# A change to a kernel

A Trainium2 kernel in raw Bass. Each change is traced through the code before it is run; then its result is given, and at the end why.

## The inputs

From the reference program:

~~~python
D_MODEL = 1024
BATCH = 1
SEQ = 256
DEPTH = 2
N_MIXERS = 2
N_A = (DEPTH + 1) // 2
N_B = DEPTH // 2
EPS = 1e-6
A_HEADS = 4
A_DQK = D_MODEL // 8
A_DV = D_MODEL // 4
A_CHUNK = 64
A_TOK = 2 * A_HEADS * A_DQK + 2 * A_HEADS * A_DV + 2 * A_HEADS
B_HEADS = 16
B_KV_HEADS = 2
B_GROUP = B_HEADS // B_KV_HEADS
B_HD = D_MODEL // 16
B_WINDOW = 128
B_BLOCK = 128
B_TOK = (B_HEADS + 2 * B_KV_HEADS) * B_HD
ROT_DIM = B_HD // 4
ROPE_THETA = 500000.0
N_MEM = 256
M_HEADS = 4
M_HD = D_MODEL // 8
M_Q = M_HEADS * M_HD
A_IN = A_TOK + M_Q
B_IN = B_TOK + M_Q
A_OUT = A_HEADS * A_DV + M_Q
B_OUT = B_HEADS * B_HD + M_Q
D_FF = 256 * ((8 * D_MODEL // 3 + 255) // 256)
DEPTH_2 = 1
CHUNK = 64
SSD_EXPAND = 2
SSD_INNER = SSD_EXPAND * D_MODEL
SSD_HEAD_DIM = 64
SSD_HEADS = SSD_INNER // SSD_HEAD_DIM
SSD_GROUPS = 4
SSD_HPG = SSD_HEADS // SSD_GROUPS
SSD_STATE = 128
SSD_CONV = 4
SSD_XBC = SSD_INNER + 2 * SSD_GROUPS * SSD_STATE
SCONV_DIM = D_MODEL
SCONV_K = 3
def setup_inputs(seed=0):
    out = dict(first_inputs(seed))
    for name, value in second_inputs(seed + 1).items():
        if name != "x":
            out[name + "_2"] = value
    return out
def setup_inputs(seed=0):
    import zlib
    import numpy as np
    out = dict(_drawn_inputs(seed))
    spreads = {}
    factors = {'mem_norm_g': 8.0,
     'ffn2_norm_g': 2.892,
     'xa_q_norm_g': 8.0,
     'xa_k_norm_g': 8.0,
     'a_h_norm_g': 3.782,
     'b_q_norm_g': 8.0,
     'b_k_norm_g': 8.0,
     'b_sinks': 200.0,
     'ssd_conv_b_2': 30.692,
     'norm_mix_w_2': 3.495,
     'd_skip_2': 57.0,
     'ssd_norm_w_2': 41.845,
     'norm_ffn_w_2': 5.353}
    for name, (base, spread) in spreads.items():
        noise = np.random.default_rng([zlib.crc32(name.encode()), seed]).standard_normal(out[name].shape)
        drawn = base * np.exp(spread * noise) if base else spread * noise
        out[name] = __import__('jax').numpy.asarray(drawn.astype(out[name].dtype))
    for name, factor in factors.items():
        out[name] = (out[name] * factor).astype(out[name].dtype)
    return out
~~~

## The kernel

This version passes the check below. Parts that the changes do not touch are left out, as marked.

~~~python
from contextlib import ExitStack
import concourse.bass as bass
import numpy as np
from concourse import mybir
F32 = mybir.dt.float32
F32R = mybir.dt.float32r
I32 = mybir.dt.int32
ALU = mybir.AluOpType
ACT = mybir.ActivationFunctionType
AXX = mybir.AxisListType.X
P = 128
T = 256
D = 1024
DT = D // P
# ... lines 15 to 18 left out
EPS = 1e-6
NEG = -1e30
A_HD, M_HD, B_HD = 128, 128, 64
# ... lines 22 to 25 left out
SETS = {"lnexp": "natural_log_exp_and_others", "silu": "silu_and_others", "exp": "exp_and_others"}
class Count:
    def __init__(self, known):
        self.n, self.known, self.found = 0, known, {}
    def __call__(self, step):
        self.n += 1
        assert step not in self.found, step
        self.found[step] = self.n
        return 1
    def at(self, step):
        return self.known[step] if self.known else 1
# ... lines 37 to 63 left out
def build(nc, a, out, known=None):
# ... lines 65 to 67 left out
    counts = {e: Count((known or {}).get(e)) for e in ("vec", "act", "pe", "pool", "root")}
    vec, act_, pe_, pool_, root_ = (counts[e] for e in ("vec", "act", "pe", "pool", "root"))
    with ExitStack() as ctx:
        def sb(name, shape, dt=F32):
            return ctx.enter_context(nc.sbuf_tensor(name, shape, dt))
        def sem(name):
            return ctx.enter_context(nc.semaphore(name))
        w_raw = sb("w_raw", [P, RING, UNIT])
        w_hi = sb("w_hi", [P, RING, UNIT], F32R)
        w_lo = sb("w_lo", [P, RING, UNIT], F32R)
        x = sb("x", [P, 2, D])
        xg_hi = sb("xg_hi", [P, DT, T], F32R)
        xg_lo = sb("xg_lo", [P, DT, T], F32R)
        y_hi = sb("y_hi", [P, 16, T], F32R)
        y_lo = sb("y_lo", [P, 16, T], F32R)
        rstd = sb("rstd", [P, T])
        r2 = sb("r2", [P, T])
        norms = sb("norms", [P, 12])
# ... lines 86 to 91 stand in the diff
        block_ones = sb("block_ones", [P, P])
        rotate = sb("rotate", [P, P])
        swap = sb("swap", [P, P])
        pair_rows = sb("pair_rows", [P, 32])
        head_rows = sb("head_rows", [P, 4, 4])
        gate_bias = sb("gate_bias", [4, 2])
        sinks = sb("sinks", [P, 16])
        inv_freq = sb("inv_freq", [P, 1])
        gain_qk = sb("gain_qk", [P, 2])
        gain_b = sb("gain_b", [P, 2])
        rope = sb("rope", [P, 2, T])
        small = sb("small", [P, 64])
        mem_k = sb("mem_k", [P, 4, T])
        mem_v = sb("mem_v", [P, 2, 512])
        scr = sb("scr", [P, 14336])
        ps = ctx.enter_context(nc.psum_tensor("ps", [P, 8, 512], F32))
        STAT = 7
        def KB(at, size):
            return scr[:, int(at * 256):int((at + size) * 256)]
# ... lines 111 to 114 left out
        sq_out = tiles(KB(0, 8), D)
        gate_s, h_s = tiles(KB(8, 2)), tiles(KB(10, 2))
        memin = tiles(KB(24, 8), D)
        fin_gain, x_gain, yout = KB(12, 4), tiles(KB(16, 8), D), tiles(KB(24, 8), D)
        w_landed = [sem(f"w_landed{s}") for s in range(RING)]
        w_rounded = sem("w_rounded")
        w_split = sem("w_split")
        w_used = sem("w_used")
        drained = [sem(f"drained{b}") for b in range(RING)]
        loaded = sem("loaded")
        gain_loaded = sem("gain_loaded")
        x_loaded, mem_loaded = sem("x_loaded"), sem("mem_loaded")
        stored = sem("stored")
        acc_ready = sem("acc_ready")
        turned = sem("turned")
        fin_loaded = sem("fin_loaded")
# ... lines 131 to 137 stand in the diff
            v = w.rearrange("(k p) c -> p k c", p=P)[:, :, bass.ds(c, 256)]
# ... lines 139 to 177 left out
        N_SMALL = sum(P // v[1].shape[1] for v in vec_rows[1:]) + 8
# ... lines 179 to 181 left out
        PHASES = [("mem", "mem", None), ("ffn0", "ffn0", None), ("mixa", "mix0", 0.5), ("ffn1", "ffn1", 1.0),
                  ("ffn2", "ffn2", 0.5), ("mixb", "mix1", 0.5), ("ffn3", "ffn3", 1.0), ("ssd", "ssd", 0.5),
                  ("ffn4", "ffn4", 0.5),
                  ("final", "final", 1.0)]
        MIXES = [p[0] for p in PHASES if not p[0].startswith("ffn")]
        LAST = ([p[0] for p in PHASES if p[0].startswith("ffn")] or [""])[-1]
        norm_of = {p[0]: (n, p[1], p[2]) for n, p in enumerate(PHASES)}
# ... lines 189 to 191 left out
        def turn_bank(n, k):
# ... lines 193 to 197 left out
            return (4 + (U[{"ssd": "dt"}.get(name, name)] + 2) % RING, STAT)[k // 2 % 2]
# ... lines 199 to 204 left out
        a_vt, a_v = tiles(KB(8, 8)), tiles(KB(16, 8), D)
# ... lines 206 to 214 left out
        m_stat, m_sum, m_inv, m_r, m_v, m_t = (small[:, 8 * k:8 * k + 8] for k in range(1, 7))
# ... lines 216 to 218 left out
        b_sqk, b_rv, b_ry, b_rt = (KB(at, 1) for at in (12, 13, 14, 15))
# ... lines 220 to 227 left out
        b_stat = sb("b_stat", [P, 5, 16, 2])
        b_r = sb("b_r", [P, 2, 16])
        b_rvt = small[:, 0:64]
# ... lines 231 to 237 left out
        select = sb("select", [32, 32], F32R)
# ... lines 239 to 243 left out
        g_v, g_y, g_t = KB(48, 2), KB(50, 2), KB(52, 2)
# ... lines 245 to 267 left out
        def wide(ap, n=2):
            return ap.unsqueeze(1).broadcast_to([ap.shape[0], n, ap.shape[1]])
        block = ctx.enter_context(nc.Block())
        @block.sync
        def _(sp):
            sp.dma_start(memin, a["mem"][0].rearrange("(k p) d -> p k d", p=P)).then_inc(mem_loaded, 16)
            sp.wait_ge(pool_done, pool_.at("rows 0"))
            sp.dma_start(rows[0:8, 0, :], vec_rows[0][1]).then_inc(gain_loaded, 16)
            def load(u, src, i=0, split_cols=False):
# ... lines 277 to 281 left out
                for j, part in enumerate(src):
                    if split_cols:
                        dst = raw.rearrange("p (k c) -> p k c", k=4)[:, :, 256 * j:256 * j + 256]
                    else:
                        dst = raw[:, 1024 * j:1024 * j + 1024].rearrange("p (k c) -> p k c", k=part.shape[1])
# ... lines 287 to 304 left out
            def small_inputs():
                for at, ap, n, tile in vec_rows[1:]:
                    w = ap.shape[1]
# ... lines 308 to 322 left out
            def mixa():
                for j, c in enumerate([A_GATES] + [256 * k for k in range(12)][:4] + [D + 256 * k for k in range(4)]
                                      + [A_TOK, A_TOK + 256] + [2 * D + 256 * k for k in range(4)]):
# ... lines 326 to 328 left out
            def mixb():
                for j, c in enumerate([B_TOK, B_TOK + 256, D] + [256 * k for k in range(4)]):
# ... lines 331 to 333 left out
            def ssd():
# ... lines 335 to 346 left out
                for j in range(4):
                    for k in range(2):
                        load(U["aproj"] + 2 * j + k, g_src(a["w_ssd_proj_2"][0][D * k:D * k + D], 256 * j))
# ... lines 350 to 356 left out
            for name, _, _ in PHASES:
                if name.startswith("ffn"):
                    ffn(int(name[3:]))
                elif name != "final":
# ... lines 361 to 369 left out
        @block.gpsimd
# ... lines 371 to 376 stand in the diff
                               pattern=[[-1, P]], channel_multiplier=1).then_inc(pool_done, pool_("ident"))
            def fill(dst, name, steps):
                pool.memset(dst, 0.0).then_inc(pool_done, pool_(name + " 0"))
                for j, (view, value, base, pattern, compare) in enumerate(steps):
                    pool.wait_ge(pool_done, pool_.at(f"{name} {j}"))
                    pool.affine_select(out=view, in_=view, compare_op=compare, fill=value, base=base, pattern=pattern,
                                       channel_multiplier=-pattern[0][0] // abs(pattern[0][0])).then_inc(pool_done, pool_(f"{name} {j + 1}"))
# ... lines 384 to 389 left out
            fill(rotate[:, :], "rotate", [s for j in (0, B_HD) for s in (
                (rotate[:, j:j + 8], -1.0, -j - 8, [[-1, 8]], ALU.not_equal),
# ... lines 392 to 397 stand in the diff
                    for j, o in enumerate((0, 2 * P)):
# ... lines 399 to 409 stand in the diff
                    pool.tensor_tensor(xt, xt, wide(rope[:, 0, :], n), ALU.mult).then_inc(pool_done, pool_(f"B cos {j}"))
# ... lines 411 to 416 stand in the diff
                    pool.wait_ge(vec_done, vec.at(f"S CB {h // 8}"))
                    pool.tensor_tensor(s_e[:, h % 6], s_e[:, h % 6], s_cb[:, h // 8], ALU.mult).then_inc(pool_done, pool_(f"S s {h}"))
            def gate(c):
                q, t0 = 2 * (c % 2), conv_tile(c)
                pool.wait_ge(act_done, act_.at(f"S th {c}"))
                pool.tensor_scalar(s_in[:, q:q + 2], s_in[:, q:q + 2], 1.0, None, ALU.add).then_inc(pool_done, pool_(f"S th {c}"))
                pool.wait_ge(pool_done, pool_.at(f"S th {c}"))
                pool.tensor_tensor(s_x[:, t0:t0 + 2], s_in[:, q:q + 2], s_cv[:, q:q + 2], ALU.mult).then_inc(pool_done, pool_(f"S x {c}"))
            def ssd():
                def squares(i):
# ... lines 427 to 430 left out
                    pool.tensor_tensor(s_zsq[:, i % 2], z[:, 0], z[:, 1], ALU.add).then_inc(pool_done, pool_(f"S zsq {i}"))
                for c in range(21):
# ... lines 433 to 435 left out
                        gate(c)
# ... lines 437 to 444 stand in the diff
            def round_(u, i=0):
# ... lines 446 to 453 left out
            def high(n, gain, half_):
                for k in range(4 * half_, 4 * half_ + 4):
                    act.wait_ge(turned, 2 * n + half_ + 1)
                    act.activation(normed_of(n)[0][:, k], block_of(n, k), ACT.Identity, scale=col(gain, k)).then_inc(xh_ready, 1)
            def square(n, tt):
# ... lines 459 to 464 left out
                act.activation(sq_out[:, tt], (x if n else memin)[:, tt], ACT.Square, accum_out=ssq[:, tt:tt + 1]).then_inc(squared, 1)
            def norm(n, gain, u):
                round_(u + 1)
                high(n, gain, 0)
                round_(u + 2)
# ... lines 470 to 485 stand in the diff
                    for tt in range(2):
                        square(n, tt)
                    round_(u + 2)
# ... lines 489 to 497 stand in the diff
                    act.activation(gate_s[:, 0], ps[:, 4, 0:256], ACT.Silu, scale=rcol[:, 0:1]).then_inc(ffn_silu, 1)
                    act.wait_ge(w_used, g + 2 + 6 * it)
                    act.activation(gate_s[:, 1], ps[:, 5, 0:256], ACT.Silu, scale=rcol[:, 1:2]).then_inc(ffn_silu, 1)
# ... lines 501 to 503 left out
                def step(g, i, p, it=0, first=False):
# ... lines 505 to 508 left out
                    silu(g, i, it)
                    round_(g + 4, it)
                    hidden_high(i, p)
# ... lines 512 to 518 stand in the diff
                    act.wait_ge(vec_done, vec.at("sine 0"))
                    for j in range(2):
# ... lines 521 to 529 left out
            def mem(n, gain):
# ... lines 531 to 533 left out
                round_(u + 1)
                high(n, gain, 1)
# ... lines 536 to 542 stand in the diff
                for j in range(2):
                    evacuated(u + j)
# ... lines 545 to 548 left out
            def query_squares(tag, u, xq, xsq, layer):
                for j in range(2):
# ... lines 551 to 553 left out
                    act.activation(q, q, ACT.Identity, scale=gain_qk[:, layer:layer + 1]).then_inc(act_done, act_(f"{tag} xq {j}"))
            def mem_exps(tag, p):
                act.wait_ge(vec_done, vec.at(f"{tag} m -max"))
                for h in range(4):
                    for tt in range(2):
                        c = 2 * h + tt
                        act.activation(p[:, c], ps[:, h, tt * T:tt * T + T], ACT.Exp, scale=m_r[:, c:c + 1], bias=m_stat[:, c:c + 1],
# ... lines 561 to 566 left out
            def mem_high(tag, base):
                act.wait_ge(pe_done, pe_.at(f"{tag} m o"))
                act.activation(y_hi[:, 8:12], tiles(ps[:, base:base + 2, :].rearrange("p a b -> p (a b)")),
# ... lines 570 to 577 stand in the diff
                act.wait_ge(vec_done, vec.at("A -abs"))
# ... lines 579 to 583 left out
                act.activation(g[:, GE], g[:, GE], ACT.Exp, scale=-1.0).then_inc(act_done, act_("A em"))
# ... lines 585 to 595 left out
                for j in range(2):
                    act.wait_ge(pe_done, pe_.at(f"A rden {j}"))
                    act.activation(a_rden[:, 2 * j:2 * j + 2], tiles(ps[:, STAT, :]), ACT.Copy).then_inc(act_done, act_(f"A rden {j}"))
# ... lines 599 to 606 left out
                for h in range(4):
                    act.wait_ge(vec_done, vec.at(f"A h {h}"))
# ... lines 609 to 616 stand in the diff
                    evacuated(u + 11 + j)
                    act.activation(a_o[:, 2 * j:2 * j + 2], a_o[:, 2 * j:2 * j + 2], ACT.Tanh,
                                   scale=0.5).then_inc(act_done, act_(f"A tanh {j}"))
# ... lines 620 to 624 left out
                mem_exps("A", p_a)
# ... lines 626 to 636 left out
                for j in range(4, 7):
# ... lines 638 to 645 stand in the diff
                    q = b_x[:, t0:t0 + w]
                    evacuated(u + 2 + j)
                    act.activation(tiles(b_sq[:, j - 1] if j else b_sqk), q, ACT.Square).then_inc(act_done, act_(f"B sq {j}"))
                    if j:
                        act.activation(q, q, ACT.Identity, scale=gain_b[:, 0:1]).then_inc(act_done, act_(f"B n {j}"))
                round_(u + 4)
# ... lines 652 to 660 stand in the diff
                mem_turned("B", pt_b, 0)
                square(2)
                act.wait_ge(pe_done, pe_.at("B k v"))
                act.activation(b_v[:, :], tiles(ps[:, STAT, 0:T], P), ACT.Copy).then_inc(act_done, act_("B v"))
                act.activation(b_kx, ps[:, STAT, T:], ACT.Copy).then_inc(act_done, act_("B kx"))
                round_(v + 1)
                mem_high("B", 0)
# ... lines 668 to 674 stand in the diff
                        for blk, (lo, hi) in enumerate(BLOCKS):
                            s = b_s[:, h % 8, lo:hi]
                            act.activation(s, s, ACT.Exp, scale=b_r[:, blk, h:h + 1], bias=b_stat[:, 1, h, blk:blk + 1],
# ... lines 678 to 684 left out
                def high_(b):
                    act.wait_ge(pe_done, pe_.at(f"B o {b}"))
                    act.activation(y_hi[:, 2 * b:2 * b + 2], tiles(ps[:, STAT, :]), ACT.Copy).then_inc(act_done, act_(f"B hi {b}"))
# ... lines 688 to 701 left out
                turned_(3)
# ... lines 703 to 710 stand in the diff
                act.wait_ge(vec_done, vec.at("S -abs"))
# ... lines 712 to 714 left out
                act.preload_act_table_set(SETS["exp"])
                def tap(c):
                    q = 2 * (c % 2)
                    evacuated(U["bc"] + c)
                    for t in range(2):
                        if c > 1:
                            act.wait_ge(pool_done, pool_.at(f"S x {c - 2}"))
                        act.activation(s_cv[:, q + t], s_in[:, q + t], ACT.Identity, scale=col("conv_w3", conv_tile(c) + t),
                                       bias=col("conv_b", conv_tile(c) + t)).then_inc(act_done, act_(f"S tap {c} {t}"))
                def tanh(c):
                    q = 2 * (c % 2)
                    act.wait_ge(vec_done, vec.at(f"S tap0 {c} 1"))
                    act.activation(s_in[:, q:q + 2], s_cv[:, q:q + 2], ACT.Tanh, scale=0.5).then_inc(act_done, act_(f"S th {c}"))
# ... lines 728 to 736 left out
                for c in range(28):
# ... lines 738 to 745 left out
                    if 13 <= c < 21:
# ... lines 747 to 749 left out
                        act.activation(s_zth[:, q], s_z[:, q], ACT.Tanh, scale=0.5).then_inc(act_done, act_(f"S zth {i}"))
                        z_square(i)
# ... lines 752 to 758 stand in the diff
                    if c == 24:
# ... lines 760 to 772 left out
                for j in range(4):
# ... lines 774 to 780 left out
                    for t in range(2):
                        act.activation(tiles(sc_v[:, q])[:, t], tiles(sc_prod[:, q])[:, t], ACT.Identity,
                                       scale=col("sconv_w2", 2 * j + t)).then_inc(act_done, act_(f"S stap {j} {t}"))
# ... lines 784 to 790 left out
            def branch_gate(g, name, j):
                evacuated(U[name] + j)
                act.activation(g, g, ACT.Tanh, scale=0.5).then_inc(act_done, act_(f"S {name} {j}"))
# ... lines 794 to 802 left out
            for name, gain, _ in PHASES:
                n = norm_of[name][0]
                if name.startswith("ffn"):
                    ffn(int(name[3:]), n, gain)
                elif name != "final":
                    {"mem": mem, "mixa": mixa, "mixb": mixb, "ssd": ssd}[name](n, gain)
            n = norm_of["final"][0]
# ... lines 810 to 823 stand in the diff
                s = u % RING
# ... lines 825 to 843 left out
            def norm(n, gain, factor, u):
# ... lines 845 to 850 left out
                split(u + 2)
# ... lines 852 to 865 stand in the diff
                dve.scalar_tensor_tensor(out=t, in0=t, scalar=-0.5, in1=v, op0=ALU.mult,
                                         op1=ALU.mult).then_inc(rs_vec, 1)
                yield
                dve.wait_ge(rs_vec, 4 * k + 3)
                dve.scalar_tensor_tensor(out=result, in0=t, scalar=1.5, in1=y, op0=ALU.add,
                                         op1=ALU.mult).then_inc(rs_vec, 1)
# ... lines 872 to 878 stand in the diff
                dve.tensor_copy(rstd[:, :], ps[:, STAT, 0:T]).then_inc(vec_done, vec(f"rstd {n}"))
                dve.wait_ge(vec_done, vec.at(f"rstd {n}"))
            def evac(dst, u, i=0, scale=1.0, r=None):
                dve.wait_ge(w_used, u + 1 + 6 * i)
                dve.scalar_tensor_tensor(out=dst, in0=tiles(ps[:, bank(u), :]), scalar=scale, in1=wide(rstd[:, :] if r is None else r),
                                         op0=ALU.mult, op1=ALU.mult).then_inc(drained[u % RING], 1)
            def ffn(f, n, gain, factor):
                u = U[f"ffn{f}"]
                if f:
                    norm(n, gain, factor, u)
# ... lines 889 to 892 left out
                def product(i):
                    for tt in range(2):
                        dve.wait_ge(ffn_silu, 2 * (NI * nth[f] + i) + tt + 1)
                        dve.scalar_tensor_tensor(out=h_s[:, tt], in0=ps[:, 4 + tt, 256:512], scalar=rcol[:, tt:tt + 1], in1=gate_s[:, tt],
# ... lines 897 to 953 left out
                split(u + 5)
# ... lines 955 to 961 stand in the diff
                    dve.scalar_tensor_tensor(out=gain_qk[:, l:l + 1], in0=col(f"xa_q{l}"), scalar=M_HD ** -0.5,
                                             in1=col(f"xa_k{l}"), op0=ALU.mult, op1=ALU.mult).then_inc(vec_done, vec(f"gain_qk {l}"))
                dve.tensor_scalar(gain_b[:, 0:1], col("b_q"), B_HD ** -0.5, None, ALU.mult).then_inc(vec_done, vec("gain_b"))
# ... lines 965 to 968 left out
            def rope_angles():
# ... lines 970 to 975 left out
                for j, shift in ((1, 0.0), (0, 0.25)):
# ... lines 977 to 982 left out
                    yield
# ... lines 984 to 992 left out
                    yield
                    dve.tensor_scalar(rope[:, j], rope[:, j], shift * two_pi, np.pi - 1e-6, ALU.add, ALU.min).then_inc(vec_done, vec(f"shifted {j}"))
                    dve.wait_ge(vec_done, vec.at(f"shifted {j}"))
                    dve.tensor_scalar(rope[:, j], rope[:, j], 1e-6 - np.pi, None, ALU.max).then_inc(vec_done, vec(f"sine {j}"))
# ... lines 997 to 1003 stand in the diff
                    dve.tensor_reduce(m_stat[:, 2 * h:2 * h + 2], tiles(ps[:, h, :]), AXX, ALU.max).then_inc(vec_done, vec(f"{tag} m max {h}"))
                dve.wait_ge(vec_done, vec.at(f"{tag} m max 3"))
                dve.scalar_tensor_tensor(out=m_stat, in0=m_stat, scalar=-1.0, in1=m_r, op0=ALU.mult,
# ... lines 1007 to 1017 left out
            def mixa(n, gain, factor):
                u, v = U["mixa"], U["mixa_out"]
                norm(n, gain, factor, u)
# ... lines 1021 to 1025 left out
                evac(a_q[:, 0:2], u + 1, scale=A_HD ** -0.5)
# ... lines 1027 to 1033 left out
                evac(a_q[:, 2:4], u + 2, scale=A_HD ** -0.5)
# ... lines 1035 to 1053 left out
                dve.tensor_copy(u_col, ps[:, STAT, 0:8]).then_inc(vec_done, vec("A u_col"))
                evac(a_vt[:, 0:2], u + 5)
                split(u + 8)
                for h in range(4):
                    dve.wait_ge(pe_done, pe_.at(f"A s {h}"))
                    dve.wait_ge(pool_done, pool_.at(f"A e {h} 1"))
# ... lines 1060 to 1066 left out
                dve.scalar_tensor_tensor(out=g[:, GL], in0=ps[0:4, STAT, 0:T], scalar=-1.0, in1=g[:, GE], op0=ALU.mult,
                                         op1=ALU.max).then_inc(vec_done, vec("A -den"))
                dve.wait_ge(vec_done, vec.at("A -den"))
                dve.tensor_tensor(g[:, GL], ps[0:4, STAT, 0:T], g[:, GL], ALU.max).then_inc(vec_done, vec("A den"))
# ... lines 1071 to 1083 left out
                evac(a_o[:, 0:2], u + 11)
# ... lines 1085 to 1091 stand in the diff
                for k in range(8):
                    dve.scalar_tensor_tensor(out=a_h[:, k], in0=a_h[:, k], scalar=col("h_norm", k), in1=tiles(KB(28, 4))[:, k // 2],
                                             op0=ALU.mult, op1=ALU.mult).then_inc(vec_done, vec(f"A hn {k}"))
                def gated(j):
                    dve.wait_ge(pool_done, pool_.at(f"A gate {j}"))
# ... lines 1097 to 1116 left out
            def mixb(n, gain, factor):
                u, v = U["mixb"], U["mixb_out"]
                norm(n, gain, factor, u)
                token_row(n)
                split(u + 3)
                def sine(j):
                    t0, w = B_STEPS[j]
                    dve.wait_ge(pe_done, pe_.at(f"B rot {j}"))
                    if j > 1:
                        dve.wait_ge(pool_done, pool_.at(f"B x {j - 2}"))
# ... lines 1127 to 1134 left out
                def maxima(b):
# ... lines 1136 to 1140 left out
                    r = b_r[:, :, 4 * b:4 * b + 4].rearrange("p b h -> p h b")
# ... lines 1142 to 1160 left out
                def low_(b):
                    dve.wait_ge(act_done, act_.at(f"B hi {b}"))
                    dve.tensor_tensor(y_lo[:, 2 * b:2 * b + 2], tiles(ps[:, STAT, :]), y_hi[:, 2 * b:2 * b + 2].bitcast(F32),
# ... lines 1164 to 1169 left out
                query_root("B")
# ... lines 1171 to 1177 stand in the diff
                mem_probs("B", p_b)
# ... lines 1179 to 1190 left out
                dve.wait_ge(pe_done, pe_.at("B qsum"))
# ... lines 1192 to 1198 stand in the diff
                probs(0)
# ... lines 1200 to 1215 left out
            def ssd(n, gain, factor):
                u = U["dt"]
                norm(n, gain, factor, u)
# ... lines 1219 to 1248 left out
                def evac_conv(c):
                    q = 2 * (c % 2)
                    if c > 1:
                        dve.wait_ge(pool_done, pool_.at(f"S x {c - 2}"))
# ... lines 1253 to 1265 left out
                def times_dt(j):
                    dve.wait_ge(pe_done, pe_.at(f"S xT {j}"))
                    for tt in range(2):
                        dst = s_xdt[:, tt, 256 * j:256 * j + 256].rearrange("p (h e) -> p h e", e=64)
                        dtc = dt_col[:, 32 * tt + 4 * j:32 * tt + 4 * j + 4].unsqueeze(2).broadcast_to([P, 4, 64])
                        dve.tensor_tensor(dst, ps[:, STAT, tt * T:tt * T + T].rearrange("p (h e) -> p h e", e=64), dtc,
# ... lines 1272 to 1287 left out
                def gate_z(i):
# ... lines 1289 to 1291 left out
                                             op1=ALU.mult).then_inc(vec_done, vec(f"S z {i}"))
# ... lines 1293 to 1301 stand in the diff
                                                 op0=ALU.mult, op1=ALU.mult).then_inc(vec_done, vec(f"S yn {k}"))
# ... lines 1303 to 1306 left out
                for c in range(28):
# ... lines 1308 to 1311 left out
                    if c == 4:
                        dve.wait_ge(pe_done, pe_.at("S cols"))
                        dve.tensor_copy(dt_col, ps[:, STAT, 0:64]).then_inc(vec_done, vec("S dt_col"))
                        dve.tensor_copy(bias_col, ps[:, STAT, 64:160]).then_inc(vec_done, vec("S bias_col"))
# ... lines 1316 to 1327 left out
                        skip(c - 11)
# ... lines 1329 to 1335 stand in the diff
                        lows(range(0, 4))
# ... lines 1337 to 1346 left out
                    elif c < 20:
                        dve.wait_ge(pool_done, pool_.at(f"S zsq {c - 14}" if c > 13 else f"S x {c - 2}"))
# ... lines 1349 to 1351 left out
                    else:
                        dve.wait_ge(pool_done, pool_.at("S zsq 7"))
# ... lines 1354 to 1431 left out
            dve.tensor_copy(cols[:, 0, 0:8], ps[:, STAT, 0:8]).then_inc(vec_done, vec("mem gain"))
            for name, gain, factor in PHASES:
                n = norm_of[name][0]
                if name.startswith("ffn"):
                    ffn(int(name[3:]), n, gain, factor)
                elif name != "final":
                    {"mem": mem, "mixa": mixa, "mixb": mixb, "ssd": ssd}[name](n, gain, factor)
            n, gain, factor = norm_of["final"]
# ... lines 1440 to 1445 left out
                dve.tensor_tensor(x_gain[:, tt, f], x[:, tt, f], fin_gain[:, f], ALU.mult).then_inc(vec_done, vec(f"x gain {j}"))
# ... lines 1447 to 1453 stand in the diff
                                  ALU.mult).then_inc(vec_done, vec(f"out {tt}"))
        @block.tensor
        def _(pe):
# ... lines 1457 to 1468 left out
            def g_unit(u, i=0, X=None, kt0=0, offs=(0, P), into=None, norm=None, opens=True, ready=None):
# ... lines 1470 to 1475 left out
                if norm is not None:
                    order = [(n, off, k) for h in range(2) for n, off in enumerate(offs) for k in range(4 * h, 4 * h + 4)]
                for n, off, k in order:
                    if norm is not None and n == 0:
                        if k == 4:
                            turn(norm, 2)
                            turn(norm, 3)
                        pe.wait_ge(xl_ready, 8 * norm + k + 1)
# ... lines 1484 to 1488 left out
            def gate_up(u, half_, it=0, norm=None, first=None):
                s = u % RING
                pe.wait_ge(w_split, u + 1 + 6 * it)
                for tt in range(2):
                    if first is not None:
                        pe.wait_ge(ffn_h, first + tt)
                    for k in range(4):
                        kt = 4 * half_ + k
                        if norm is not None and tt == 0:
                            pe.wait_ge(xl_ready, 8 * norm + kt + 1)
# ... lines 1499 to 1502 left out
                    if norm is not None and norm > 1 and half_ == 0 and tt == 0:
                        turn(norm, 2)
                        turn(norm, 3)
                last.then_inc(w_used, 1)
            def d_unit(u, it=0, Y=None, y0=0, start=False, norm=None, hidden=None):
# ... lines 1508 to 1510 left out
                for j, (tt, h) in enumerate(QUARTERS):
                    tok = slice(tt * P, tt * P + P)
                    for k in range(2):
                        last = row_passes(quarter(tt, h), yh[:, y0 + k, tok], yl[:, y0 + k, tok], s, k * D + 512 * h,
                                          start and k == 0, k == 1)
                    if norm is not None and j < 3:
                        last.then_inc(acc_ready, 1)
                    if norm is not None and norm < len(PHASES) - 1 and j in (1, 2):
                        turn(norm, j - 1)
# ... lines 1520 to 1530 left out
            def token_row(n):
                pe.wait_ge(rs_vec, root_.at(f"norm {n}") + 3)
                for tt in range(2):
                    last = pe.matmul(ps[:, STAT, tt * P:tt * P + P], rcol[:, tt:tt + 1].broadcast_to([P, P]), ident[:, :], start=True, stop=True)
                last.then_inc(stat_done, 1)
            def ffn(f, n):
# ... lines 1537 to 1540 left out
                gate_up(u, 0, norm=n)
                if f == 0:
                    mem_values(u - 2)
                gate_up(u + 1, 1, norm=n)
# ... lines 1545 to 1626 left out
            def mixa(n):
# ... lines 1628 to 1687 left out
                pe.wait_ge(rs_vec, root_.at("A heads"))
# ... lines 1689 to 1705 left out
            def mixb(n):
# ... lines 1707 to 1717 left out
                def scores(b):
                    pe.wait_ge(pool_done, pool_.at(f"B x {b + 1}"))
                    if b == 0:
                        pe.wait_ge(act_done, act_.at("B kx"))
                    for h in range(4 * b, 4 * b + 4):
# ... lines 1723 to 1725 left out
                        keys = b_x[half_, 8] if h // 8 == e else b_kx[half_, :]
# ... lines 1727 to 1729 left out
                        pe.matmul(o[:, P:384], q[:, P:], keys, start=True, stop=True).then_inc(pe_done, pe_(f"B s {h}"))
# ... lines 1731 to 1773 left out
                pe.matmul(ps[:, STAT, T:], block_ones[:, :], b_sqk, start=True, stop=True).then_inc(pe_done, pe_("B sum"))
# ... lines 1775 to 1780 left out
                pe.wait_ge(pool_done, pool_.at("B x 0"))
                for kt in range(2):
                    pe.transpose(ps[:, STAT, kt * P:kt * P + P], b_x[:, 9, kt * P:kt * P + P], ident[:, :])
                pe.matmul(ps[:, STAT, T:], swap[:, :], b_x[:, 8], start=True, stop=True).then_inc(pe_done, pe_("B k v"))
# ... lines 1785 to 1813 left out
            def ssd(n):
# ... lines 1815 to 1820 left out
                def products(half_):
                    pe.wait_ge(pool_done, pool_.at(f"S x {2 + half_}"))
# ... lines 1823 to 1826 left out
                def x_turned(j):
                    pe.wait_ge(pool_done, pool_.at(f"S x {j + 4}"))
# ... lines 1829 to 1842 left out
                def scan(j):
# ... lines 1844 to 1848 left out
                    for h in range(4 * j, 4 * j + 4):
                        pe.wait_ge(pool_done, pool_.at(f"S s {h}"))
# ... lines 1851 to 1856 left out
                def z_sum(i):
# ... lines 1858 to 1861 left out
                    pe.wait_ge(pool_done, pool_.at(f"S zsq {i}"))
# ... lines 1863 to 1897 left out
            pe.wait_ge(pool_done, pool_.at("ident"))
            pe.wait_ge(gain_loaded, 16)
            pe.transpose(ps[:, STAT, 0:8], rows[0:8, 0, :], ident[0:8, 0:8]).then_inc(pe_done, pe_("mem gain"))
# ... lines 1901 to 1929 left out
~~~

## The check

Each version is built for the chip and then run in the instruction-level simulator with its race detector on. The run must end, and the outputs must be finite and agree with the reference within bounds. A version can fail by a data race, a semaphore race, a deadlock, NaN or inf, wrong values, a read of memory that it has not written, or a refusal by the build. The simulator fills memory that was never written with NaN and refuses most reads of bytes that still belong to an earlier tile. The race detector takes semaphore waits and drains, with what follows from them, as order. Queue order serves between TensorE's matmuls and transposes, except in the row-tile case below; on another engine it does not order a compute instruction's write after an earlier compute instruction's read, whatever the distance. It also counts as data races, when nothing orders them, two engines on one PSUM bank and 32-partition quadrant, reads included; two matmuls from different row tiles of one tiling mode into one bank and quadrant; and two Pool instructions in which different Q7 cores both read or both write the same 16 partitions, the cores being counted from each operand's start partition. A wait on an engine's compute instruction covers its earlier compute instructions. Most reads of SBUF or PSUM bytes last written under another tensor's name are refused, padding included.

## Change 1, to the kernel above

~~~diff
--- before.py
+++ after.py
@@ -86,6 +86,7 @@
         ssq, rn_v, rn_y, rn_t, rcol = norms[:, 0:4], norms[:, 4:6], norms[:, 6:8], norms[:, 8:10], norms[:, 10:12]
         ident = sb("ident", [P, P])
         ones = sb("ones", [P, P])
+        neg_half = sb("neg_half", [P, 32])
         cols = sb("cols", [P, 3, P])
         mask = sb("mask", [P, 384])
         window = sb("window", [P, 384])
@@ -131,7 +132,7 @@
         x_new = sem("x_new")
         xh_ready, xl_ready = sem("xh_ready"), sem("xl_ready")
         squared, stat_done = sem("squared"), sem("stat_done")
-        rs_vec, rs_act = sem("rs_vec"), sem("rs_act")
+        rs_vec, rs_act, rs_pool = sem("rs_vec"), sem("rs_act"), sem("rs_pool")
         ffn_gu, ffn_silu, ffn_h, ffn_ht, ffn_hh, ffn_hl = (sem(n) for n in ("ffn_gu", "ffn_silu", "ffn_h", "ffn_ht", "ffn_hh", "ffn_hl"))
         vec_done, act_done, pe_done, pool_done = (sem(n) for n in ("vec_done", "act_done", "pe_done", "pool_done"))
         def g_src(w, c):
@@ -371,6 +372,7 @@
         def _(pool):
             pool.memset(rows[:, :, :], 0.0).then_inc(pool_done, pool_("rows 0"))
             pool.memset(ones[:, :], 1.0).then_inc(pool_done, pool_("ones"))
+            pool.memset(neg_half[:, :], -0.5).then_inc(pool_done, pool_("neg_half"))
             pool.memset(ident[:, :], 0.0).then_inc(pool_done, pool_("ident 0"))
             pool.wait_ge(pool_done, pool_.at("ident 0"))
             pool.affine_select(out=ident[:, :], in_=ident[:, :], compare_op=ALU.not_equal, fill=1.0, base=0,
@@ -392,6 +394,10 @@
                 (rotate[:, j + 8:j + 16], 1.0, -j, [[-1, 8]], ALU.not_equal))])
             fill(swap[:, :], "swap", [(swap[:, 0:64], 1.0, -64, [[-1, 64]], ALU.not_equal),
                                       (swap[:, 64:P], 1.0, 0, [[-1, 64]], ALU.not_equal)])
+            def root(name, y, v):
+                pool.wait_ge(pool_done, pool_.at("neg_half"))
+                pool.wait_ge(rs_vec, root_.at(name))
+                pool.tensor_tensor(y, v, neg_half[:, 0:v.shape[1]], ALU.pow).then_inc(rs_pool, 1)
             def mixa():
                 for h in range(4):
                     pool.wait_ge(act_done, act_.at(f"A e {h}"))
@@ -399,11 +405,13 @@
                         blk = a_e[:, h, o:o + P]
                         pool.affine_select(out=blk, in_=blk, compare_op=ALU.is_ge, fill=0.0, base=0, pattern=[[1, P]],
                                            channel_multiplier=-1).then_inc(pool_done, pool_(f"A e {h} {j}"))
+                root("A query", m_r, m_v)
                 for j in range(4):
                     pool.wait_ge(act_done, act_.at(f"A tanh {j}"))
                     og = a_o[:, 2 * j:2 * j + 2]
                     pool.tensor_scalar(og, og, 0.5, 0.5, ALU.mult, ALU.add).then_inc(pool_done, pool_(f"A gate {j}"))
             def mixb():
+                root("B query", m_r, m_v)
                 for j, (t0, n) in enumerate(B_STEPS):
                     xt = b_x[:, t0:t0 + n]
                     pool.wait_ge(pe_done, pe_.at(f"B rot {j}"))
@@ -411,6 +419,7 @@
                     pool.wait_ge(vec_done, vec.at(f"B sin {j}"))
                     pool.wait_ge(pool_done, pool_.at(f"B cos {j}"))
                     pool.tensor_tensor(xt, xt, tiles(b_rot[:, j % 2])[:, 0:n], ALU.add).then_inc(pool_done, pool_(f"B x {j}"))
+                root("B queries", b_r[:, :, :].rearrange("p a b -> p (a b)"), b_rvt[:, 0:32])
             def weigh(j):
                 for h in range(4 * j, 4 * j + 4):
                     pool.wait_ge(act_done, act_.at(f"S e {h}"))
@@ -437,8 +446,10 @@
                     if c > 12:
                         squares(c - 13)
             for name, _, _ in PHASES[:-1]:
+                root(f"norm {norm_of[name][0]}", rn_y, rn_v)
                 if name in ("mixa", "mixb", "ssd"):
                     {"mixa": mixa, "mixb": mixb, "ssd": ssd}[name]()
+            root("final", rn_y, rn_v)
         @block.scalar
         def _(act):
             roots = [0]
@@ -470,16 +481,19 @@
                 square(n, 0)
                 high(n, gain, 1)
                 square(n, 1)
-            def root(y, v):
+            def rooted(name):
+                act.wait_ge(rs_vec, root_.at(name) + 3)
+            def root(y, v, name):
                 k = roots[0]
                 roots[0] += 1
                 act.preload_act_table_set(SETS["lnexp"])
-                act.wait_ge(rs_vec, 4 * k + 1)
+                act.wait_ge(rs_vec, root_.at(name))
                 act.activation(y, v, ACT.Ln).then_inc(rs_act, 1)
                 act.wait_ge(rs_act, 2 * k + 1)
                 act.activation(y, y, ACT.Exp, scale=-0.5).then_inc(rs_act, 1)
             def ffn(f, n, gain):
                 u = U[f"ffn{f}"]
+                act.preload_act_table_set(SETS["silu"])
                 if f:
                     norm(n, gain, u)
                 else:
@@ -489,9 +503,7 @@
                     for j in range(2):
                         act.wait_ge(pe_done, pe_.at("M v"))
                         act.activation(mem_v[:, j], ps[:, 2 + j, :], ACT.Copy).then_inc(act_done, act_(f"M v {j}"))
-                root(rn_y, rn_v)
-                act.preload_act_table_set(SETS["silu"])
-                act.wait_ge(rs_vec, root_.at(f"norm {n}") + 3)
+                rooted(f"norm {n}")
                 round_(u + 3)
                 def silu(g, i, it=0):
                     act.wait_ge(ffn_gu, NI * nth[f] + i + 1)
@@ -512,7 +524,7 @@
                 silu(u, 0)
                 step(u + 2, 1, 1, first=True)
                 if f == 0:
-                    root(KB(48, 4), KB(44, 4))
+                    root(KB(48, 4), KB(44, 4), "keys")
                     act.preload_act_table_set(SETS["silu"])
                 step(u + 5, 2, 0)
                 if f == 1:
@@ -536,7 +548,6 @@
                 for tt in range(2):
                     square(n, tt)
                 round_(u + 2)
-                root(rn_y, rn_v)
                 round_(u + 3)
                 for half_ in range(2):
                     high(n + 1, PHASES[1][1], half_)
@@ -570,8 +581,8 @@
                                ACT.Copy).then_inc(act_done, act_(f"{tag} m hi"))
             def mixa(n, gain):
                 u, v = U["mixa"], U["mixa_out"]
+                act.preload_act_table_set(SETS["lnexp"])
                 norm(n, gain, u)
-                root(rn_y, rn_v)
                 round_(u + 3)
                 round_(u + 4)
                 g = a_rows[0:4]
@@ -609,8 +620,7 @@
                     act.activation(a_hsq[:, 2 * h:2 * h + 2], a_h[:, 2 * h:2 * h + 2],
                                    ACT.Square).then_inc(act_done, act_(f"A hsq {h}"))
                 round_(u + 14)
-                root(m_r, m_v)
-                root(KB(28, 4), KB(24, 4))
+                root(KB(28, 4), KB(24, 4), "A heads")
                 act.preload_act_table_set(SETS["exp"])
                 round_(u + 15)
                 def tanh(j):
@@ -638,8 +648,8 @@
                     round_(v + j)
             def mixb(n, gain):
                 u, v = U["mixb"], U["mixb_out"]
+                act.preload_act_table_set(SETS["lnexp"])
                 norm(n, gain, u)
-                root(rn_y, rn_v)
                 round_(u + 3)
                 def square(j):
                     t0, w = B_STEPS[j]
@@ -652,9 +662,8 @@
                 query_squares("B", u, xq_b, xsq_b, 1)
                 round_(u + 5)
                 square(0)
-                root(m_r, m_v)
                 round_(u + 6)
-                root(b_ry, b_rv)
+                root(b_ry, b_rv, "B keys")
                 mem_exps("B", p_b)
                 square(1)
                 round_(v)
@@ -668,7 +677,6 @@
                 square(3)
                 round_(v + 2)
                 square(4)
-                root(b_r[:, :, :].rearrange("p a b -> p (a b)"), b_rvt[:, 0:32])
                 def exps(b):
                     act.wait_ge(vec_done, vec.at(f"B sink {b}"))
                     for h in range(4 * b, 4 * b + 4):
@@ -703,8 +711,8 @@
                 high_(3)
             def ssd(n, gain):
                 u = U["dt"]
+                act.preload_act_table_set(SETS["lnexp"])
                 norm(n, gain, u)
-                root(rn_y, rn_v)
                 round_(u + 3)
                 round_(u + 4)
                 act.activation(a_log, a_log, ACT.Exp).then_inc(act_done, act_("S a"))
@@ -752,7 +760,7 @@
                     if 21 <= c < 25:
                         branch_gate(s_gate[:, c - 21], "ga", c - 21)
                     if c in (19, 23):
-                        root(g_y, g_v)
+                        root(g_y, g_v, f"groups {c}")
                         act.preload_act_table_set(SETS["exp"])
                     if c == 21:
                         high_tiles(range(0, 8))
@@ -810,14 +818,13 @@
             for j, (tt, h) in enumerate(QUARTERS):
                 act.wait_ge(x_new, 4 * (n - 2) + j + 1)
                 act.activation(sq_out[:, tt, 512 * h:512 * h + 512], x[:, tt, 512 * h:512 * h + 512], ACT.Square, accum_out=ssq[:, j:j + 1]).then_inc(squared, 1)
-            root(rn_y, rn_v)
             for tt in range(2):
-                act.wait_ge(rs_vec, 4 * roots[0])
+                rooted("final")
                 act.wait_ge(vec_done, vec.at(f"x gain {2 + tt}"))
                 act.activation(yout[:, tt, 512:], x_gain[:, tt, 512:], ACT.Identity, scale=rcol[:, tt:tt + 1]).then_inc(act_done, act_(f"out {2 + tt}"))
         @block.vector
         def _(dve):
-            roots = [0]
+            roots, by_act, by_pool = [0], [0], [0]
             def split(u, i=0):
                 if isinstance(i, int) and u + 6 * i >= NU:
                     return
@@ -852,14 +859,18 @@
             def root(*args, **kw):
                 for _ in root_steps(*args, **kw):
                     pass
-            def root_steps(result, stat, v, y, t, scale, eps=EPS, name=None):
+            def root_steps(name, result, stat, v, y, t, scale, eps=EPS, pool=False):
                 k = roots[0]
                 roots[0] += 1
-                if name:
-                    root_.found[name] = 4 * k + 1
+                root_.found[name] = 4 * k + 1
                 dve.tensor_scalar(v, stat, scale, eps, ALU.mult, ALU.add).then_inc(rs_vec, 1)
                 yield
-                dve.wait_ge(rs_act, 2 * k + 2)
+                if pool:
+                    by_pool[0] += 1
+                    dve.wait_ge(rs_pool, by_pool[0])
+                else:
+                    by_act[0] += 1
+                    dve.wait_ge(rs_act, 2 * by_act[0])
                 dve.tensor_tensor(t, y, y, ALU.mult).then_inc(rs_vec, 1)
                 yield
                 dve.wait_ge(rs_vec, 4 * k + 2)
@@ -872,7 +883,7 @@
                 dve.wait_ge(rs_vec, 4 * k + 4)
             def token_root(n):
                 dve.wait_ge(squared, 2 * n + 2)
-                root(rcol, ssq[:, 0:2], rn_v, rn_y, rn_t, 1.0 / D, name=f"norm {n}")
+                root(f"norm {n}", rcol, ssq[:, 0:2], rn_v, rn_y, rn_t, 1.0 / D, pool=True)
             def token_row(n):
                 token_root(n)
                 dve.wait_ge(stat_done, MIXES.index(PHASES[n][0]) + 1)
@@ -955,7 +966,7 @@
             def mem_keys():
                 r = KB(48, 4)
                 dve.wait_ge(vec_done, vec.at("M ksum"))
-                yield from root_steps(r, KB(44, 4), KB(44, 4), r, KB(52, 4), 1.0 / M_HD)
+                yield from root_steps("keys", r, KB(44, 4), KB(44, 4), r, KB(52, 4), 1.0 / M_HD)
                 dve.tensor_tensor(mem_k[:, :], mem_k[:, :], tiles(r), ALU.mult).then_inc(vec_done, vec("mem_k"))
             def gains():
                 for l in range(2):
@@ -997,7 +1008,7 @@
                     yield
             def query_root(tag):
                 dve.wait_ge(pe_done, pe_.at(f"{tag} xsum"))
-                root(m_r, ps[:, STAT, 0:8], m_v, m_r, m_t, 1.0 / M_HD)
+                root(f"{tag} query", m_r, ps[:, STAT, 0:8], m_v, m_r, m_t, 1.0 / M_HD, pool=True)
             def mem_max(tag):
                 for h in range(4):
                     dve.wait_ge(pe_done, pe_.at(f"{tag} m s {h}"))
@@ -1085,7 +1096,7 @@
                 split(u + 14)
                 query_root("A")
                 dve.wait_ge(pe_done, pe_.at("A hsum"))
-                root(KB(28, 4), ps[:, 0:2, :].rearrange("p a b -> p (a b)"), KB(24, 4), KB(28, 4), KB(32, 4), 1.0 / T, name="A heads")
+                root("A heads", KB(28, 4), ps[:, 0:2, :].rearrange("p a b -> p (a b)"), KB(24, 4), KB(28, 4), KB(32, 4), 1.0 / T)
                 evac(a_o[:, 2:4], u + 12)
                 split(u + 15)
                 mem_max("A")
@@ -1171,7 +1182,7 @@
                 evac(b_x[:, 0:2], u + 3)
                 mem_max("B")
                 dve.wait_ge(pe_done, pe_.at("B sum"))
-                root(b_ry, ps[:, STAT, T:], b_rv, b_ry, b_rt, 1.0 / B_HD)
+                root("B keys", b_ry, ps[:, STAT, T:], b_rv, b_ry, b_rt, 1.0 / B_HD)
                 dve.scalar_tensor_tensor(out=b_x[:, 8], in0=b_x[:, 8], scalar=col("b_k"), in1=b_ry, op0=ALU.mult,
                                          op1=ALU.mult).then_inc(vec_done, vec("B n 0"))
                 split(u + 6)
@@ -1192,7 +1203,7 @@
                 dve.tensor_copy(b_rows, ps[0:16, STAT, 0:T]).then_inc(vec_done, vec("B qsum"))
                 dve.wait_ge(pe_done, pe_.at("B qcol"))
                 q_v, q_t = b_rvt[:, 0:32], b_rvt[:, 32:64]
-                root(b_r[:, :, :].rearrange("p a b -> p (a b)"), ps[:, STAT, T:T + 32], q_v, b_r[:, :, :].rearrange("p a b -> p (a b)"), q_t, 1.0 / B_HD)
+                root("B queries", b_r[:, :, :].rearrange("p a b -> p (a b)"), ps[:, STAT, T:T + 32], q_v, b_r[:, :, :].rearrange("p a b -> p (a b)"), q_t, 1.0 / B_HD, pool=True)
                 maxima(0)
                 split(v + 2)
                 window_scores(1)
@@ -1293,9 +1304,10 @@
                     dve.wait_ge(vec_done, vec.at(f"S z {i}"))
                     dve.wait_ge(vec_done, vec.at(f"S y {2 * i + 1}"))
                     dve.tensor_tensor(s_x[:, 2 * i:2 * i + 2], s_x[:, 2 * i:2 * i + 2], z, ALU.mult).then_inc(vec_done, vec(f"S yz {i}"))
-                def group_root(i):
+                def group_root(c):
+                    i = (c - 19) // 4
                     dve.wait_ge(pe_done, pe_.at(f"S zsum {4 * i + 3}"))
-                    root(g_y, ps[:, STAT if i == 0 else 1, :], g_v, g_y, g_t, 1.0 / 512, 4 * EPS)
+                    root(f"groups {c}", g_y, ps[:, STAT if i == 0 else 1, :], g_v, g_y, g_t, 1.0 / 512, 4 * EPS)
                 def normed(ks):
                     for k in ks:
                         dve.scalar_tensor_tensor(out=s_x[:, k], in0=s_x[:, k], scalar=col("ssd_norm", k), in1=tiles(g_y)[:, k // 4 % 2],
@@ -1329,7 +1341,7 @@
                     if 13 <= c < 21:
                         gate_z(c - 13)
                     if c in (19, 23):
-                        group_root((c - 19) // 4)
+                        group_root(c)
                     if c == 21:
                         normed(range(0, 8))
                     if c == 22:
@@ -1447,7 +1459,7 @@
             dve.wait_ge(squared, 2 * n + 4)
             dve.tensor_tensor(ssq[:, 0:2], ssq[:, 0:2], ssq[:, 2:4], ALU.add).then_inc(vec_done, vec("ssq"))
             dve.wait_ge(vec_done, vec.at("ssq"))
-            root(rcol, ssq[:, 0:2], rn_v, rn_y, rn_t, 1.0 / D)
+            root("final", rcol, ssq[:, 0:2], rn_v, rn_y, rn_t, 1.0 / D, pool=True)
             for tt in range(2):
                 dve.wait_ge(vec_done, vec.at(f"x gain {tt}"))
                 dve.tensor_scalar(yout[:, tt, 0:512], x_gain[:, tt, 0:512], rcol[:, tt:tt + 1], None,
~~~

### Trace

1. Inventory, in diff order.
- New SBUF tensor `neg_half` [P, 32], new semaphore `rs_pool`, and a Pool memset of -0.5 that counts on `pool_done`.
- New Pool `root(name, y, v)`: waits `neg_half` and `rs_vec`, computes `pow`, increments `rs_pool`.
- Pool calls: `A query` after the `A e` selects, `B query` before the B steps, `B queries` after them, `norm n` at each phase head, `final` at the end.
- ScalarE: `rooted`, a named `root`, table preloads moved to phase heads, and the roots for norms, `m_r`, `b_r` and final removed.
- VectorE: `by_act` and `by_pool` counters, names for all roots, `pool=True` on the norms, both queries, `B queries` and final; `group_root` now takes c.

2. Operands of the Pool instruction. `pool.tensor_tensor(y, v, neg_half[:, 0:v.shape[1]], ALU.pow)` takes widths 2 for `rn_v`, 8 for `m_v`, 32 for `b_rvt[:, 0:32]`. The output `b_r[:, :, :].rearrange("p a b -> p (a b)")` is [P, 2·16] = 32 columns. `neg_half` has 32 columns, so no slice overruns. Everything is fp32 SBUF; the PSUM input of the statistic stays on VectorE in `dve.tensor_scalar(v, stat, ...)`, so GpSimd never touches PSUM. All operands start at partition 0, so each Q7 core keeps to its own 16 partitions. The Trainium skill does not say whether GpSimd takes `pow` between two tensors; that remains a small risk.

3. Value. v = stat·scale + eps is positive, since the statistics are sums of squares. v^-0.5 equals the former exp(-0.5·ln v). The following `t = y*y`, `-0.5*t*v`, `(t+1.5)*y` is one Newton step and refines either seed. No NaN arises.

4. First write of `neg_half`. The memset increments `pool_done`, and `pool.wait_ge(pool_done, pool_.at("neg_half"))` precedes every use, which covers the read even between consecutive Pool instructions. Adding a counted step shifts later pool counts, but the other engines use `pool_.at(name)`, so they follow.

5. Does `rs_pool` match by order? Phases: mem 0, ffn0 1, mixa 2, ffn1 3, ffn2 4, mixb 5, ffn3 6, ssd 7, ffn4 8, final 9. Pool emits norm 0, 1, 2, A query, norm 3, 4, 5, B query, B queries, norm 6, 7, 8, final: 13 increments. VectorE calls its pool roots as norm 0, 1, 2, then `query_root("A")`, norms 3, 4, 5, `query_root("B")`, B queries, norms 6, 7, 8, final. The first wait is 1, the A query wait is 4, B queries is 9, and final is 13. Each matches. The bodies of `mem` and part of `ffn` on VectorE are left out; the removed ScalarE roots show one norm root in each.

6. Does `rs_act` match? ScalarE roots left: keys, A heads, B keys, groups 19, groups 23. VectorE's non-pool roots are the same five in that order. Root 0 gives 2 increments against wait `2 * by_act[0]` = 2; the middle one (B keys) gives 6 against 6; the last gives 10 against 10. ScalarE's own `2 * k + 1` stays right because `roots[0]` counts only its own roots. `rs_vec` retains four increments per root in VectorE order, and named `root_.at(name)` gives 4k+1. In `final`, `rooted` waits 4k+4, the former `4 * roots[0]`.

7. Names: does `group_root(c)` map properly? c=19 gives i=0, bank STAT, `S zsum 3`; c=23 gives i=1, bank 1, `S zsum 7`. ScalarE uses `f"groups {c}"` with the same values. Keys, A heads and B keys agree too.

8. Deadlock in mixa? Pool does the selects `A e h j`, then waits for A query, then the gates. VectorE waits `A e {h} 1` before `query_root("A")`, which Pool has already supplied. The gates wait on ScalarE tanh, which follows the A heads root; that in turn follows A query on VectorE. Nothing before A query needs a gate, so the chain moves.

9. Deadlock in mixb? Pool waits for B query before `B x 0`. On VectorE `query_root("B")` precedes `evac(b_x[:, 0:2], u + 3)` and the key normalization `B n 0`, so no B x is needed earlier. B queries comes on Pool after every `B x j`, and each needs `B sin j` from VectorE. If `sine(4)` came after `root("B queries"...)` the two would wait on each other. The deciding calls lie in left-out lines around 1179 to 1190 and 1200 to 1215. `B qsum` needs all squares, which need all evacuations, and VectorE waits for `B qsum` before this root. That permits early sines without proving them. This is the main open liveness risk.

10. Data order of the pool roots. VectorE writes v with increment 4k+1, and Pool waits exactly that before reading v. VectorE rewrites `rn_v` only after it waited `rs_pool` of that root. Pool overwrites `rn_y` at the next root after 4k+1, which covers VectorE's earlier last read of y. For `m_r` in mixb, the ScalarE reads in mixa precede the later `squared` increments, which VectorE awaits in `token_root`, and Pool follows VectorE. That closes the WAR.

11. `b_r` is read by ScalarE `exps`, which waits `B sink {b}`, a VectorE step after the root. `q_t` = small 32:64 overlaps `m_r` and `m_v`. The `mem_exps` reads come before square 1 on ScalarE, and `B qsum` depends on the squares, so VectorE's write is ordered.

12. What did the lost `rs_act` waits cover? In the norm, ScalarE's last step before the removed root is `square(n, 1)`, and VectorE still waits `squared >= 2n+2`. In ffn0 the `M v` copies read banks 2 and 3 after the squares. Products and down matmuls need `ffn_silu`, which ScalarE issues later than those copies, so accumulation into banks 2 and 3 follows. In mixa, `A hsum` covers the `A hsq` squares before VectorE writes `KB(24, 4)`; the y and t buffers `KB(28, 4)` and `KB(32, 4)` follow the remaining A heads handshake.

13. Lost ScalarE waits on `rs_vec`: the ffn keeps `rooted(f"norm {n}")` before `scale=rcol`. Mixes reach their scaled data through `evacuated` or vec waits. Round steps have code left out.

14. ffn preloads silu, and norm uses only Copy, Square and Identity, which are filler functions. B exps still run under lnexp as loaded by the B keys root. The keys root reloads silu afterwards.

15. Space. `turn_bank` picks 4 + (..) % RING beside STAT=7, suggesting RING 3; with UNIT 2048 the weights are 73,728 bytes. Printed tensors then add to 209,356 bytes before hidden ones, against about 212,992. The growth is 128 bytes. The total cannot be formed, so overflow is possible but not indicated.

16. Weighing. Counts, names, values and buffer order all hold. No fault is certain. Remaining risks rank as a refusal (`pow` on Pool, or space), then the hidden position of `sine(4)`. The riskiest new access is Pool's write of `b_r` and read of `b_rvt`, closed by `pool.wait_ge(rs_vec, root_.at(name))` and `dve.wait_ge(rs_pool, by_pool[0])`. The forecast is a pass.

Verdict before the run: it passes the check (chance of passing: 80 in 100).

### Result

The version passed the check. It also gave the right result on a Trainium2 chip.

## Why change 1 passed

A near version was refused by the build:

~~~text
AssertionError: tensor_scalar on nc.gpsimd: op0=add and op1=pow must each be one of bypass, add, subtract, mult, max, min, is_equal, is_gt, is_ge, is_le, is_lt, the Pool engine's TENSOR_SCALAR op set (neuron-cc: NCC_IXCG966 "Instruction engine check failed (Pool)"; a bit-vector op pair is a Vector-engine-only form there, NCC_IBIR766). not_equal and the bit-vector ops run on nc.vector.tensor_scalar; divide, pow, mod and abs_max on neither engine's tensor_scalar
  line 1935, in program: return nc, build(nc, a, out, known)
  line 370, in build: @block.gpsimd
  line 446, in _: root(f"norm {norm_of[name][0]}", rn_y, rn_v)
[cut]
~~~

From that version to this one:

~~~diff
--- before.py
+++ after.py
@@ -87,4 +87,5 @@
         ident = sb("ident", [P, P])
         ones = sb("ones", [P, P])
+        neg_half = sb("neg_half", [P, 32])
         cols = sb("cols", [P, 3, P])
         mask = sb("mask", [P, 384])
@@ -372,4 +373,5 @@
             pool.memset(rows[:, :, :], 0.0).then_inc(pool_done, pool_("rows 0"))
             pool.memset(ones[:, :], 1.0).then_inc(pool_done, pool_("ones"))
+            pool.memset(neg_half[:, :], -0.5).then_inc(pool_done, pool_("neg_half"))
             pool.memset(ident[:, :], 0.0).then_inc(pool_done, pool_("ident 0"))
             pool.wait_ge(pool_done, pool_.at("ident 0"))
@@ -394,6 +396,7 @@
                                       (swap[:, 64:P], 1.0, 0, [[-1, 64]], ALU.not_equal)])
             def root(name, y, v):
+                pool.wait_ge(pool_done, pool_.at("neg_half"))
                 pool.wait_ge(rs_vec, root_.at(name))
-                pool.tensor_scalar(y, v, 0.0, -0.5, ALU.add, ALU.pow).then_inc(rs_pool, 1)
+                pool.tensor_tensor(y, v, neg_half[:, 0:v.shape[1]], ALU.pow).then_inc(rs_pool, 1)
             def mixa():
                 for h in range(4):
~~~

The riskiest new operation is the seed on Pool, `pool.tensor_tensor(y, v, neg_half[:, 0:v.shape[1]], ALU.pow)`. Taking the exponent from a tensor keeps it legal.

The near version wrote `pool.tensor_scalar(y, v, 0.0, -0.5, ALU.add, ALU.pow)`. The build refused it because `pow` is not in the Pool TENSOR_SCALAR op set. Its message adds that neither engine's tensor_scalar takes `pow`. That rule comes from the message. No printed page states that Pool's tensor_tensor accepts `pow`; the passing build and the correct chip result show it for these fp32 operands.

The new form needs -0.5 in memory. `neg_half` is 32 columns wide, and the calls use 2, 8 and 32. Its memset counts "neg_half", and `pool.wait_ge(pool_done, pool_.at("neg_half"))` orders the write before each use.

The handshake holds as well. Pool waits `root_.at(name)` after VectorE writes v, and VectorE waits `by_pool[0]` before reading y. Thirteen Pool roots meet thirteen `pool=True` roots in the same order. The five ScalarE roots give ten increments, matching `2 * by_act[0]`.

The trace in hindsight. The forecast was right. Steps 5, 6 and 10 decided it, and their recounts hold: 13 Pool increments, 10 ScalarE increments, and names in matching order. Step 2 left open whether Pool takes `pow` between two tensors; the result settles that. Step 9 rested on left-out lines for the place of `sine(4)`; the pass rules out that deadlock. Step 14 treated Square as a filler function, which no printed page names as one; the correct chip result removes the doubt for this run. Step 15 took RING as 3 and UNIT as 2048 by inference; under those values its 209,356 bytes recount correctly, and the build shows that the kernel fits.

To carry over. When a change moves a power onto Pool, check the op against the set of that exact instruction form, since Pool's tensor_scalar refuses `pow` while its tensor_tensor took it here. Then check that the constant operand tensor is wide enough and waited for.
